# A change to a kernel

A Trainium2 kernel in raw Bass. Each change is traced through the code before it is run; then its result is given, and at the end why.

## The inputs

From the reference program:

~~~python
D_MODEL = 1024
BATCH = 1
SEQ = 512
DEPTH = 1
CHUNK = 64
Q_BLOCK = 128
MEM_TOKENS = 256
D_MIX = D_MODEL
RWKV_HEAD = 64
RWKV_WIDTH = D_MIX // 2
RWKV_HEADS = RWKV_WIDTH // RWKV_HEAD
DECAY_LORA = 64
AAA_LORA = 64
GATE_LORA = 128
RWKV_COLS = 3 * RWKV_WIDTH + DECAY_LORA + AAA_LORA + GATE_LORA
GN_EPS = 64e-5
DIFF_WIDTH = D_MIX - RWKV_WIDTH
DIFF_HEADS = 4
DIFF_VDIM = DIFF_WIDTH // DIFF_HEADS
DIFF_QKDIM = DIFF_VDIM // 2
DIFF_COLS = 3 * DIFF_WIDTH
D_IN_TOTAL = RWKV_COLS + DIFF_COLS
MEM_HEADS = 4
MEM_HEAD_DIM = D_MODEL // MEM_HEADS
D_FF = 4 * D_MODEL
RMS_EPS = 1e-5
NEG_INF = -1e30
DEPTH_2 = 2
HEAD_DIM = 128
EPS = 1e-6
N_HEADS_A = 4
A_WIDTH = N_HEADS_A * HEAD_DIM
IDX_HEADS = 8
IDX_DIM = 64
IDX_TOPK_MAX = 256
N_HEADS_B = 4
GLA_DK = 64
GLA_DV = 128
GLA_GATE_RANK = 16
GLA_TAU = 16.0
B_WIDTH = N_HEADS_B * GLA_DV
N_HEADS_C = 8
C_WIDTH = N_HEADS_C * HEAD_DIM
SB_QBLOCK = 128
ROPE_THETA = 500000.0
ROPE_FRACTION = 4
D_FF_2 = 4 * D_MODEL
def setup_inputs(seed=0):
    out = dict(first_inputs(seed))
    for name, value in second_inputs(seed + 1).items():
        if name != "x":
            out[name + "_2"] = value
    return out
def setup_inputs(seed=0):
    import zlib
    import numpy as np
    out = dict(_drawn_inputs(seed))
    spreads = {}
    factors = {'a0': 2.705,
     'k_k': 2.719,
     'lnx_b': 4.222,
     'norm_mem_w': 6.081,
     'norm_src_w': 4.614,
     'gq_a_2': 8.0,
     'gk_a_2': 8.0,
     'g_gla_2': 6.909,
     'gq_c_2': 8.0,
     'gk_c_2': 8.0}
    for name, (base, spread) in spreads.items():
        noise = np.random.default_rng([zlib.crc32(name.encode()), seed]).standard_normal(out[name].shape)
        drawn = base * np.exp(spread * noise) if base else spread * noise
        out[name] = __import__('jax').numpy.asarray(drawn.astype(out[name].dtype))
    for name, factor in factors.items():
        out[name] = (out[name] * factor).astype(out[name].dtype)
    return out
~~~

## The kernel

This version passes the check below. Parts that the changes do not touch are left out, as marked.

~~~python
from contextlib import ExitStack
import math
import numpy as np
import concourse.bass as bass
from concourse import mybir
F32 = mybir.dt.float32
F32R = mybir.dt.float32r
ACT = mybir.ActivationFunctionType
ALU = mybir.AluOpType
AX = mybir.AxisListType
LN_EXP = "natural_log_exp_and_others"
P = 128
S = 512
KT = 8
TT = S // P
# ... lines 16 to 20 left out
STREAM = [("rwkv_lora", 2), ("rwkv_k", 4), ("rwkv_r", 4), ("rwkv_v", 4),
# ... lines 22 to 25 left out
          ("a_q", 4), ("a_k", 4), ("a_v", 4), ("b_v", 4), ("b_og", 4), ("out_ab", 8),
# ... lines 27 to 29 left out
UNIT = {}
UNITS = 0
for _name, _n in STREAM:
    UNIT[_name] = UNITS
    UNITS += _n
STREAM_UNITS = -(-UNITS // BODY) * BODY
AT, FETCH = {}, []
for _name, _n in STREAM:
    AT[_name] = len(FETCH)
    if _name != "misc":
        FETCH += range(UNIT[_name], UNIT[_name] + _n)
POSITIONS = len(FETCH)
def loads(u):
# ... lines 43 to 49 stand in the diff
FILL_ENDS = {}
_done = 0
for _p in FILL:
    _next = min(_done + FILL_SIZE[_p], MEM_MMS)
    FILL_ENDS[_p] = [*range(_done // 24, _next // 24)]
    _done = _next
assert _done == MEM_MMS
CONSTS = [("ones", 128), ("scalars", 8), ("ident", 128), ("eye64", 64), ("bd_ones", 128), ("center", 128), ("reset64", 512),
          ("m_strict", 64), ("m_incl", 64), ("m_low0", 64), ("m_up0", 64), ("m_up", 5 * 64),
          ("chunk_bias", 64),
# ... lines 60 to 64 left out
for _name, _n in CONSTS:
    CO[_name] = (N_CONST, _n)
    N_CONST += _n
# ... lines 68 to 76 left out
for _name, _n in VECS:
    VO[_name] = (N_VEC, _n)
    N_VEC += _n
# ... lines 80 to 142 left out
        self.sems, self.own, self.n, self.latest = sems, own, {}, None
    def inc(self, name=None):
        name = name or self.own
        self.n[name] = self.n.get(name, 0) + 1
        self.latest = (self.sems[name], self.n[name])
        return self.sems[name], 1
def build(nc, x_d, mem_d, w_d, c_d, v_d, out_d):
    ctx = ExitStack()
    with ctx:
# ... lines 152 to 167 left out
        AR, AR_PARTS = sb_both("AR", [P, NA, S])
# ... lines 169 to 171 left out
        PB = [ctx.enter_context(nc.psum_tensor(f"PB{i}", [P, S], F32)) for i in range(8)]
        names = ["w_used", "w_round", "w_split", "x_hi", "x_lo", "vt_ev", "vt_tr", "hid_sq", "hid_hi", "half_h", "act_step",
                 "dve_step", "mem_in", "c_in", "c_rest", "v_in", "stored", "norm_h", "norm_sq", "norm_acc", "norm_ms",
                 "norm_rs", "norm_out", "sq_used", "fin_sq", "fin_used", "fin_rs1", "fin_ms2", "fin_rs2", "rs_ab", "rs_tok", "rs_tok_ev",
                 "ev_act", "ev_dve", "c_ev", "lora_in", "kk_sq", "bonus_in", "prep_mm", "prep_act", "prep_dve", "sig_ready",
# ... lines 177 to 183 left out
                 "og_act", "gla_out", "g_ede", "ke_in", "ke_tr", "ke_ev", "kv2_mm", "sh_ev", "go_mm", "go_sq", "go_nm", "go_ln", "go_rs",
                 "go_ev", "c_sq", "c_nm", "c_rs", "c_sc", "c_rln", "c_abs", "c_exp", "c_l", "c_nl", "c_la", "c_prob"]
        sems = {n: ctx.enter_context(nc.semaphore(n)) for n in names}
# ... lines 187 to 237 left out
        def tile(t):
            return slice(t * P, (t + 1) * P)
# ... lines 240 to 242 left out
        TOKA, TOKB, TOKK, TOKV = ([pk(a, 1, 128) for a in ab] for ab in ((54, 63), (55, 56), (57, 58), (59, 60)))
# ... lines 244 to 259 left out
        SPLITS = {"mix": [53, 54, 55, 56, 57, 59, 60, 58], "src": None, "out": range(40, 48), "mem": [15, 16, 17, 18, 27, 28, 29, 30],
                  "mo": [23, 24, 25, 26, 37, 38, 39, 2], "mlp0": range(48, 56), "ab": [34, 56, 57, 58, 59, 60, 61, 62],
# ... lines 262 to 268 left out
        SPLIT_NO = {name: n for n, name in enumerate(SPLITS)}
# ... lines 270 to 277 left out
        QA, KA, VA = AR[:, 6:10, :], AR[:, 10:14, :], AR[:, 14:18, :]
        GQ, GK, GV, OG = AR[:, 18:20, :], AR[:, 20:22, :], AR[:, 22:26, :], AR[:, 26:30, :]
# ... lines 280 to 288 left out
        GKT = AR[:, 38:40, :].rearrange("p a (t n) -> p (a t) n", n=256)
        GSH = AR[:, 40:42, :].rearrange("p a (t n) -> p (a t) n", n=256)
        GSQ = AR[:, 44:48, :]
        APR, APT = AR[:, 35:37, :], AR[:, 38:40, :]
        IW = SM[:, 80:112].rearrange("p (t h) -> p t h", h=8)
        TOP = SM[:, 112:120]
        NGT = SM[:, 120:121]
        GQS, GCS = SM[:, 121:122], SM[:, 122:123]
        RSTOK, GFM, GLAST = SM[:, 124:128], SM[:, 128:136], SM[:, 136:144]
        VT = {"diff": 0, "mem": 4, "ab": 12, "c": 20}
# ... lines 299 to 306 stand in the diff
        INDEX_STEPS = [(t, h) for t in range(1, TT) for h in range(8)]
        def ab_bank(i):
            return 3 if i == 29 else i % 2 if i < 5 else (i - 1) % 2
# ... lines 310 to 316 stand in the diff
        CL, CN, CPR = (AR[:, a:a + 4, :] for a in (24, 28, 32))
        CR, CSQ, CRS = (AR[:, a:a + 2, :] for a in (36, 38, 40))
        CPT = AR[:, 42:46, :]
        C_ROUNDS = range(-4, 19)
        def PT_of(name):
            return {"diff": PT, "mem": MPT, "A": APT}[name]
        block = ctx.enter_context(nc.Block())
        @block.sync
        def _(sp):
            sp.dma_start(C[:, 0:FIRST_CONSTS], c_d[:, 0:FIRST_CONSTS]).then_inc(sems["c_in"], 16)
# ... lines 327 to 340 left out
            for u in range(RING, POSITIONS):
                sp.wait_ge(sems["w_used"], u - RING + 1)
                if u == AT["i_k"]:
                    for n, name in enumerate(("misc", "i_k")):
                        to = W[:, u % RING, :].rearrange("p (k n) -> p k n", n=P)[:, :, 64 * n:64 * n + 64]
                        of = w_d[UNIT[name], :, :].rearrange("p (k n) -> p k n", n=P)[:, :, 0:64]
                        sp.dma_start(to, of).then_inc(slot_loaded[u % RING], 16)
                    continue
                sp.dma_start(W[:, u % RING, :], w_d[FETCH[u], :, :]).then_inc(slot_loaded[u % RING], 16)
                if u == AT["out"] + RING - 1:
                    for k in range(0, KT, 2):
                        sp.dma_start(H[:, k:k + 2, :], x_d[:, k:k + 2, :]).then_inc(x_in[k // 2], 16)
                n = u - AT["mem_o"] - RING
# ... lines 354 to 361 left out
        def _(pool):
# ... lines 363 to 369 left out
            for u in range(1, POSITIONS):
                pool.wait_ge(slot_loaded[u % RING], loads(u))
                if u >= RING:
                    pool.wait_ge(sems["w_used"], u - RING + 1)
# ... lines 374 to 381 left out
        def _(act):
            A = Count(sems, "act_step")
            def f(out, in_, func, **k):
                return act.activation(out, in_, func, **k)
# ... lines 386 to 390 left out
            def split_residual(n, x, w, sq, acc):
                for k in range(KT):
                    act.wait_ge(sems["norm_h"], RES[n] + k + 1)
                    f(x_hi(x, k), H[:, k, :], ACT.Copy, scale=w(k)).then_inc(*A.inc("x_hi"))
# ... lines 395 to 397 left out
            def round_plane(x, k):
                f(x_hi(x, k), x_full(x, k), ACT.Copy).then_inc(*A.inc("x_hi"))
            def used(name, i):
                act.wait_ge(sems["w_used"], AT[name] + i + 1)
# ... lines 402 to 408 left out
            for n in range(KT // 2):
                act.wait_ge(x_in[n], 16)
                for k in (2 * n, 2 * n + 1):
                    f(x_hi("mix", k), H[:, k, :], ACT.Copy, scale=vec("norm_mix", k, k + 1)).then_inc(*A.inc("x_hi"))
# ... lines 413 to 421 left out
            for k in range(KT):
                f(x_hi("src", k), MT[:, k, :], ACT.Copy, scale=vec("norm_src", k, k + 1)).then_inc(*A.inc("x_hi"))
# ... lines 424 to 431 left out
            for p in range(4):
                for half, (dst, bias) in enumerate(((SIG, "w0"), (AG, "a0"))):
# ... lines 434 to 436 left out
            for p in range(4):
                act.wait_ge(sems["prep_mm"], 8 + p + 1)
                f(GT[:, p, :], PB[4 + p][:, :], ACT.Copy).then_inc(*A.inc("prep_act"))
# ... lines 440 to 450 left out
            def value_tokens_ev(m):
                act.wait_ge(sems["vt_tr"], VT["diff"] + m + 1)
                f(DV[:, m, :], PB[V_BANK[m]][:, :], ACT.Copy).then_inc(*A.inc("ev_act"))
            act.wait_ge(sems["kk_mul"], 4)
            def tr_evac(name, j, n, bank=0):
# ... lines 456 to 459 left out
                f(PT_of(name)[:, j % 2, 0:n * P], PB[bank][:, 0:n * P], ACT.Copy).then_inc(*A.inc("tr_ev"))
            steps = STEPS["diff"]
            for i in range(len(steps) + LAG + 1):
                if i < len(steps):
# ... lines 464 to 469 left out
                    for m, pr in enumerate((PR1, PR2)):
# ... lines 471 to 477 left out
                if 0 <= j < len(steps) and steps[j][1] == TT - 1:
                    h = steps[j][0]
                    act.wait_ge(sems["pv_mm"], j + 1)
                    f(HN[:, 4 + h, :], PB[2 + h % 2][:, :], ACT.Copy).then_inc(*A.inc("od_ev"))
            def tokens_ev(t, n, bank):
                act.wait_ge(sems["ch_tr"], 4 * t + n + 1)
                f((TOKA, TOKV, TOKB, TOKK)[n][t % 2], PB[bank][:, :].rearrange("p (a n) -> p a n", n=P), ACT.Copy)\
                    .then_inc(*A.inc("ch_trev"))
            def level_ev(t, l):
                act.wait_ge(sems["lv_tu"], 5 * t + l + 1)
                if l < 4:
                    f(AR[:, TU_[t % 2], :], PB[0][:, :], ACT.Copy).then_inc(*A.inc("lv_tev"))
                f(AR[:, TU_[t % 2] + 1, :], PB[2][:, :], ACT.Copy).then_inc(*A.inc("lv_uev"))
            def y_evict(t):
                act.wait_ge(sems["y_mm"], t + 1)
                for c in range(2):
                    o = t * P + 64 * c
                    f(HN[:, 0:4, o:o + 64], PB[5 + c][:, 0:256].rearrange("p (a n) -> p a n", n=64), ACT.Copy).then_inc(*A.inc("y_ev"))
# ... lines 496 to 508 left out
            for t in range(TT):
# ... lines 510 to 528 left out
                f(P1, PB[6][:, :].rearrange("p (a n) -> p a n", n=P), ACT.Copy).then_inc(*A.inc("p1_ev"))
                level_ev(t, 4)
                act.wait_ge(sems["ta_mm"], t + 1)
                for c in range(2):
                    f(TA[:, 4 * c:4 * c + 4, :], PB[4 + c][:, 0:256].rearrange("p (a n) -> p a n", n=64), ACT.Copy)\
                        .then_inc(*A.inc("ta_ev"))
                act.wait_ge(sems["w1_mm"], t + 1)
                f(W1, PB[2][:, :].rearrange("p (a n) -> p a n", n=P), ACT.Copy, scale=-1.0).then_inc(*A.inc("w1_ev"))
# ... lines 537 to 553 left out
            for m in range(8):
                act.wait_ge(sems["vt_tr"], VT["mem"] + m + 1)
                f(MV[:, :, tile(m)], PB[4 + m % 4][:, 0:MEM].rearrange("p (t n) -> p t n", t=2), ACT.Copy).then_inc(*A.inc("ev_act"))
# ... lines 557 to 565 left out
            for i in range(len(steps) + PIPE):
# ... lines 567 to 572 left out
                if i >= PIPE:
                    h, t = steps[i - PIPE]
                    act.wait_ge(sems["pv_mm"], b + i - PIPE + 1)
                    f(MO[:, 2 * h:2 * h + 2, tile(t)], PB[2 + (i - PIPE) % 2][:, 0:MEM].rearrange("p (j n) -> p j n", j=2), ACT.Copy)\
# ... lines 577 to 583 left out
            def mlp(n):
                for half in range(2):
                    done = 32 * n + 16 * half
                    for j in range(16):
# ... lines 588 to 590 left out
                        f(MAH[:, j, :], RL[:, j % 2, :], ACT.Copy).then_inc(sems["hid_hi"], 1)
            mlp(0)
            for k in range(KT):
                act.wait_ge(sems["norm_h"], RES[N_FINAL] + k + 1)
                f(x_hi("ab", k), H[:, k, :], ACT.Copy, scale=GFM[:, k:k + 1]).then_inc(*A.inc("x_hi"))
# ... lines 596 to 609 left out
            def token_rs(n):
                act.wait_ge(sems["rs_tok"], n + 1)
                f(RSTOK, PB[4][:, 0:TT], ACT.Copy).then_inc(*A.inc("rs_tok_ev"))
                act.wait_ge(*A.latest)
            def scaled_tokens(dst, bank):
                for t in range(TT):
                    ins = f(dst[:, tile(t)], PB[bank][:, tile(t)], ACT.Copy, scale=RSTOK[:, t:t + 1])
                ins.then_inc(*A.inc("ev_act"))
            def head_rstd(j, bank, out, done, nm, nr, base):
                act.wait_ge(sems[nm], j + 1)
                if j >= 2:
                    act.wait_ge(sems[done], base + j - 1)
                f(out, PB[bank][:, :], ACT.Ln, scale=1.0 / P, bias=sc("eps2")).then_inc(*A.inc())
                act.wait_ge(*A.latest)
# ... lines 624 to 630 stand in the diff
                if i - 1 in V_AT:
                    n = V_AT.index(i - 1)
                    act.wait_ge(sems["vt_tr"], VT["ab"] + n + 1)
                    scaled_tokens(v_plane(n), 2)
                if i < 5 or i in V_AT:
                    r = slice(64, P) if i == 4 else slice(0, P)
                    dst = IQ[:, i, :] if i < 4 else IK if i == 4 else v_plane(V_AT.index(i))
                    act.wait_ge(sems["w_used"], ab_used(i))
                    f(dst[r], PB[ab_bank(i)][r, :], ACT.Copy).then_inc(*A.inc("ev_act" if i < 5 else "vt_ev"))
                if i == 26:
                    for n in range(2):
# ... lines 642 to 647 stand in the diff
                    for p in range(2):
                        act.wait_ge(sems["gate_in"], p + 1)
                        f(GE[1][:, p, :], GE[0][:, p, :], ACT.Abs).then_inc(*A.inc())
                    act.wait_ge(*A.latest)
                    f(GE[1], GE[1], ACT.Exp, scale=-1.0).then_inc(*A.inc())
                    act.wait_ge(*A.latest)
                    f(GE[1], GE[1], ACT.Ln, bias=sc("one")).then_inc(*A.inc("gate_ln"))
                if 8 <= i < 12:
                    for n in range(6 * (i - 8), 6 * (i - 8) + 6):
                        w = (INDEX_STEPS[n][0] + 1) * P
                        act.wait_ge(sems["idx_mm"], n + 1)
                        f(PB[4 + n % 4][:, 0:w], PB[4 + n % 4][:, 0:w], ACT.Relu, scale=0.125).then_inc(*A.inc("idx_r"))
                if i in QK_AT:
                    j = QK_AT.index(i)
                    if j >= 2:
                        act.wait_ge(sems["a_mm"], j - 1)
                    act.wait_ge(sems["ev_dve"], EVD[i])
                    f(SQA[:, j % 2, :], rope_plane(5 + j), ACT.Square).then_inc(*A.inc("a_sq"))
                if i - 1 in QK_AT:
                    j = QK_AT.index(i - 1)
# ... lines 668 to 674 left out
                if i in LEVEL_AT and LEVEL_AT[i] == 7:
                    for x, n in enumerate(LEVEL_ORDER):
                        act.wait_ge(sems["lvl_mm"], 28 + x + 1)
                        dst, src = (v.rearrange("p (a n) -> p a n", n=P)[0:64, :, 64:P] for v in (ATT[:, n, :], PB[4 + n][:, :]))
                        f(dst, src, ACT.Copy).then_inc(*A.inc("lv_e"))
# ... lines 680 to 697 left out
            steps = STEPS["A"]
            b = BASE["A"]
            for i in range(len(steps) + PIPE):
                if 2 <= i < len(steps) + 2:
                    tr_evac("A", i - 2, steps[i - 2][1] + 1, 2)
                if i < len(steps):
                    w = (steps[i][1] + 1) * P
                    act.wait_ge(sems["sc_max"], b + i + 1)
                    if i >= 2:
                        act.wait_ge(sems["tr_mm"], b + i - 1)
# ... lines 708 to 714 stand in the diff
                        round_plane("oab", 4 + h)
                if i >= PIPE:
                    h, t = steps[i - PIPE]
                    act.wait_ge(sems["pv_mm"], b + i - PIPE + 1)
                    f(HN[:, h, tile(t)], PB[3 + (i - PIPE) % 2][:, 0:P], ACT.Copy).then_inc(*A.inc("o_ev"))
                    if t == TT - 1:
                        act.wait_ge(sems["o_ev"], 16 + i - PIPE + 1)
                        round_plane("oab", h)
            split_residual(N_FFN0, "mlp1", lambda k: vec("g_ffn0", k, k + 1), RL, ACC)
            rstd(N_FFN0, "eps2")
# ... lines 725 to 730 left out
            def c_transposed(j):
# ... lines 732 to 735 left out
                f(CPT[:, j % 4, 0:w], PB[0][:, 0:w], ACT.Copy).then_inc(*A.inc("tr_ev"))
# ... lines 737 to 741 left out
            for r in C_ROUNDS:
# ... lines 743 to 770 left out
                if r % 2 == 0 and 2 <= r <= 16:
                    act.wait_ge(sems["vt_tr"], VT["c"] + r // 2)
                    scaled_tokens(CV[:, r // 2 - 1, :], 7)
                if r % 2 == 0 and hd < 8:
                    for c, x in enumerate((CQ, CK)):
# ... lines 776 to 781 left out
                if r % 2 and 1 <= r <= 15:
                    act.wait_ge(sems["w_used"], AT["c_in"] + c_unit(r // 2, 2) + 1)
                    f(CV[:, r // 2, :], PB[2][:, :], ACT.Copy).then_inc(*A.inc("vt_ev"))
# ... lines 785 to 788 left out
                if r >= 3:
                    h, t = steps[2 * r - 6]
                    act.wait_ge(sems["pv_mm"], b + 2 * r - 4)
                    f(CQ[:, h, t * P:(t + 2) * P], PB[1][:, 0:2 * P], ACT.Copy).then_inc(*A.inc("o_ev"))
# ... lines 793 to 799 left out
        def _(dve):
# ... lines 801 to 819 left out
            def split_residual(n, unit, bank, x, w, sq, acc, per=1):
                base = SPLIT_NO[x] * KT
                for k in range(KT + 1):
                    if k < KT:
                        dve.wait_ge(sems["w_used"], AT[unit] + per * (k + 1))
# ... lines 825 to 834 left out
            def hidden(n, half):
                done = 32 * n + 16 * half
                up = AT[f"up{n}{'ab'[half]}"]
                if half == 0:
                    dve.wait_ge(sems["norm_rs"], RS_DONE[RSN[n]])
                for j in range(17):
                    if j < 16:
                        dve.wait_ge(sems["w_used"], up + j + 1)
# ... lines 843 to 849 left out
            def mlp(n):
                hidden(n, 0)
                for k in range(KT):
                    dve.wait_ge(sems["w_used"], AT[f"down{n}a"] + 2 * (k + 1))
# ... lines 854 to 878 left out
            def shift(m, name=None):
                cur = PX[:, m, 1:PW]
                dve.wait_ge(sems["w_used"], AT["rwkv_lora"] + m + 1)
                tt(cur, PB[m % 4][:, :], RS0, ALU.mult).then_inc(*D.inc("ev_dve"))
# ... lines 883 to 922 left out
            for m in range(4):
                dve.wait_ge(sems["w_used"], AT["diff_q"] + m + 1)
                stt(DQ[:, m, :], PB[(14 + m) % 4][:, :], 0.125, RS0, ALU.mult, ALU.mult).then_inc(*D.inc("ev_dve"))
# ... lines 926 to 935 left out
            for p in range(4):
# ... lines 937 to 941 left out
                dve.wait_ge(sems["w_used"], AT["diff_k"] + p + 1)
                tt(DK[:, p, :], PB[(18 + p) % 4][:, :], RS0, ALU.mult).then_inc(*D.inc("ev_dve"))
# ... lines 944 to 948 left out
            def value_ev(m):
                dve.wait_ge(sems["w_used"], AT["diff_v"] + m + 1)
                tt(DV[:, m, :], PB[V_BANK[m]][:, :], RS0, ALU.mult).then_inc(*D.inc("vt_ev"))
            value_ev(0)
            steps = STEPS["diff"]
            for i in range(len(steps) + 2):
                if i < len(steps):
                    w = (steps[i][1] + 1) * P
                    dve.wait_ge(sems["sc_mm"], i + 1)
                    banks = [PB[4 + 2 * (i % 2)], PB[5 + 2 * (i % 2)]]
                    for pb in banks:
                        tt(pb[:, w - 64:w], pb[:, w - 64:w], cst("chunk_bias"), ALU.add).then_inc(*D.inc())
                    dve.wait_ge(*D.latest)
                    for m, pb in enumerate(banks):
# ... lines 963 to 987 left out
            def masked(t, name, plane, banks, mask):
                dve.wait_ge(sems[name + "_mm"], t + 1)
                for q in range(2):
                    tt(quads(AR[:, plane + q, :], 2), quads(PB[banks[q]][:, :], 2), pair_mask(mask), ALU.mult)\
# ... lines 992 to 1024 left out
            def mem_evict(m):
                dve.wait_ge(sems["w_used"], AT["mem_v"] + m + 1)
                dve.wait_ge(sems["norm_rs"], RS_DONE[N_SRC])
                pb = PB[1][:, 0:MEM]
                if m < 8:
                    tt(MV[:, :, tile(m)], pb.rearrange("p (t n) -> p t n", t=2), RSS.rearrange("p (t n) -> p t n", t=2), ALU.mult)\
                        .then_inc(*D.inc("vt_ev"))
# ... lines 1032 to 1087 left out
            def mem_query(m):
                dve.wait_ge(sems["norm_rs"], RS_DONE[N_MEM])
                dve.wait_ge(sems["w_used"], AT["mem_q"] + m + 1)
# ... lines 1091 to 1137 left out
            base = SPLIT_NO["ab"] * KT
            for k in range(KT + 1):
                if k < KT:
                    dve.wait_ge(sems["w_used"], AT["down0b"] + 2 * (k + 1))
                    tt(H[:, k, :], H[:, k, :], PB[6 + k % 2][:, :], ALU.add).then_inc(*D.inc("norm_h"))
                if k:
                    dve.wait_ge(sems["x_hi"], base + k)
                    stt(x_lo("ab", k - 1), H[:, k - 1, :], GFM[:, k - 1:k], x_hi("ab", k - 1).bitcast(F32), ALU.mult, ALU.subtract)\
# ... lines 1146 to 1168 left out
            def rope(j):
                cos, sin = (COSI, SINI) if j < 5 else (cst("cos_a"), cst("sin_a"))
                x = rope_plane(j)
                dve.wait_ge(sems["rope_mm"], j + 1)
                tt(PB[3][:, :], PB[3][:, :], sin, ALU.mult).then_inc(*D.inc())
                if j >= 5:
                    stt(x, x, GQS if j < 9 else vec("gk_a"), cos, ALU.mult, ALU.mult).then_inc(*D.inc())
                    dve.wait_ge(*D.latest)
                    tt(PB[3][:, :], PB[3][:, :], x, ALU.add).then_inc(*D.inc())
                    dve.wait_ge(*D.latest)
                    dve.wait_ge(sems["a_rs"], j - 4)
                    tt(x, PB[3][:, :], RA[:, (j - 5) % 2, :], ALU.mult).then_inc(*D.inc("rope_ev"))
                    return
                tt(x, PB[2][:, :] if j == 4 else x, cos, ALU.mult).then_inc(*D.inc())
                dve.wait_ge(*D.latest)
# ... lines 1184 to 1190 stand in the diff
            def final_scale(k):
                stt(H[:, k, :], H[:, k, :], vec("norm_final", k, k + 1), RS1, ALU.mult, ALU.mult).then_inc(*D.inc())
            for j in range(5):
                if j >= 3:
                    evict(2 + j)
                rope(j)
                if j < 4:
                    final_scale(2 * j)
                    final_scale(2 * j + 1)
                if j == 4:
# ... lines 1201 to 1203 left out
            evict(7)
# ... lines 1205 to 1217 left out
            for n, (t, h) in enumerate(INDEX_STEPS):
                w = (t + 1) * P
                if n % 6 == 0 and n < 18:
                    evict(8 + n // 6)
# ... lines 1222 to 1239 left out
            def topk_round(t, n):
                w = (t + 1) * P
                src = SCORE[:, t, 0:w] if n == 0 else WORK[:, 0:w]
                dve.wait_ge(*D.latest)
                dve.max(TOP, src).then_inc(*D.inc())
                dve.wait_ge(*D.latest)
                if n < 15:
                    dve.match_replace(WORK[:, 0:w], TOP, src, -3.0e38).then_inc(*D.inc())
                else:
                    topk_end(t)
            def topk_end(t):
# ... lines 1251 to 1253 left out
                ts(EQ[:, 0:w], s, thr, None, ALU.is_equal).then_inc(*D.inc())
                ts(s, s, thr, NEG, ALU.is_le, ALU.mult).then_inc(*D.inc())
                dve.wait_ge(*D.latest)
                dve.tensor_reduce(NGT, s, AX.X, ALU.add).then_inc(*D.inc())
                dve.tensor_tensor_scan(WORK[:, 0:w], cst("ones", 0, 1).to_broadcast([P, w]), EQ[:, 0:w], 0.0, ALU.mult, ALU.add)\
                    .then_inc(*D.inc())
                dve.wait_ge(*D.latest)
                ts(NGT, NGT, 1.0 / NEG, 128.5 - w, ALU.mult, ALU.add).then_inc(*D.inc())
                dve.wait_ge(*D.latest)
                stt(EQ[:, 0:w], WORK[:, 0:w], NGT, EQ[:, 0:w], ALU.is_le, ALU.mult).then_inc(*D.inc())
# ... lines 1264 to 1271 stand in the diff
                    mask = cst("gla_mask", 7 * P, 8 * P) if l == 0 else cst("gla_mask", (l - 1) * P, l * P)
                    for x, n in enumerate(LEVEL_ORDER if l < 7 else ()):
                        dve.wait_ge(sems["lvl_mm"], 4 * l + x + 1)
                        if l == 0:
                            dst, src = (v.rearrange("p (a n) -> p a n", n=P) for v in (ATT[:, n, :], PB[4 + n][:, :]))
                            tt(dst, src, mask.unsqueeze(1).to_broadcast([P, 4, P]), ALU.mult).then_inc(*D.inc("lvl_ev"))
                        else:
                            size = LEVELS[l]
                            dst, src = (v.rearrange("p (a g h n) -> p a g h n", a=4, h=2, n=size)[:, :, :, 1, :]
                                        for v in (ATT[:, n, :], PB[4 + n][:, :]))
# ... lines 1282 to 1288 left out
                            d_, s_, e_ = (v if l == 0 else v.rearrange("p a (g h n) -> p (a g) h n", h=2, n=size)[:, :, half, :]
                                          for v in (dst, src, GE[(l + 1) % 2]))
                            tt(d_, s_, e_, ALU.mult).then_inc(*D.inc("lv_in"))
                    else:
                        dve.wait_ge(sems["lvl_mm"], 32)
                        dve.wait_ge(sems["g_ede"], 1)
                        tt(GKE, GK, GED, ALU.mult).then_inc(*D.inc("ke_in"))
                        tt(GQE, GQ, GEB, ALU.mult).then_inc(*D.inc("ke_in"))
                    if l + 3 <= 8:
                        dve.wait_ge(sems["lv_in"], 2 * l + 2)
                        if l + 2 > 2:
# ... lines 1300 to 1306 stand in the diff
                dve.wait_ge(sems["kv2_mm"], max(t + 1, 2))
                bank, o = (6, 256 * t) if t < 2 else (7, 0)
                dve.wait_ge(sems["g_eb"], 1)
                if t == 0:
                    dve.tensor_copy(GSH[:, 1, :], PB[bank][:, o:o + 256]).then_inc(*D.inc("sh_ev"))
                else:
                    dve.wait_ge(*D.latest)
                    for p in range(2):
                        e = t * P + P - 1
                        stt(GSH[:, t + 1, p * P:(p + 1) * P], GSH[:, t, p * P:(p + 1) * P], GEB[:, p, e:e + 1],
# ... lines 1317 to 1322 stand in the diff
            def gla_gate(h):
                dve.wait_ge(sems["go_ev"], h + 1)
                dve.wait_ge(sems["og_act"], h + 1)
                tt(HN[:, 4 + h, :], GSQ[:, h, :], OG[:, h, :], ALU.mult).then_inc(*D.inc("gla_out"))
            steps = STEPS["A"]
            for i in range(len(steps) + 1):
                if i < len(steps):
                    h, t = steps[i]
                    w = (t + 1) * P
                    dve.wait_ge(sems["sc_mm"], BASE["A"] + i + 1)
# ... lines 1333 to 1337 left out
                    dve.wait_ge(*D.latest)
                    rd(nmax(i), pb[:, 0:w], ALU.max, negate=True).then_inc(*D.inc("sc_max"))
                if i:
                    j = i - 1
                    w = (steps[j][1] + 1) * P
                    dve.wait_ge(sems["sc_exp"], EXPB["A"] + j + 1)
                    dve.reciprocal(recip(j), psum_of(j)).then_inc(*D.inc())
                    dve.wait_ge(*D.latest)
                    ts(APR[:, j % 2, 0:w], APR[:, j % 2, 0:w], recip(j), None, ALU.mult).then_inc(*D.inc("prob"))
                if i == 1:
# ... lines 1348 to 1354 stand in the diff
                    gla_gate(3)
                j = i - PIPE - 1
                if 4 <= i < 8:
                    rest("oab", i, i - 4)
                if j >= 0 and steps[j][1] == TT - 1:
                    rest("oab", steps[j][0], 4 + steps[j][0])
            rest("oab", 3, 7)
            split_residual(N_FFN0, "out_ab", lambda k: OAB_BANK[k], "mlp1", lambda k: vec("g_ffn0", k, k + 1), RL, ACC)
            mlp(1)
            split_residual(N_MIX1, "down1b", lambda k: 6 + k % 2, "c", lambda k: vec("g_mix1", k, k + 1), RL, ACC, 2)
# ... lines 1365 to 1369 left out
            def c_evict(c, h):
                dve.wait_ge(sems["w_used"], AT["c_in"] + c_unit(h, c) + 1)
# ... lines 1372 to 1406 left out
            for k in range(KT):
                dve.wait_ge(sems["w_used"], AT["down2b"] + 2 * (k + 1))
                tt(H[:, k, :], H[:, k, :], PB[6 + k % 2][:, :], ALU.add).then_inc(*D.inc("norm_h"))
        @block.tensor
        def _(pe):
# ... lines 1412 to 1435 left out
            def project(n, bank0, ev, x, first=False, width=S, banks=4, evbase=0, norm=None):
                for m in range(n):
                    u = unit[0]
                    b = (bank0 + m) % banks
                    if first == "unit":
                        if m == 0:
                            first_unit(b, x, u, norm, width)
                        else:
                            take(b)
                            product(PB[b][:, :], weights(u, u), planes_of(x)).then_inc(*T.inc("w_used"))
                    else:
                        take(b)
                        product(PB[b][:, 0:width], weights(u, u), planes_of(x, 0, width)).then_inc(*T.inc("w_used"))
                    unit[0] += 1
                    free[b] = (ev, evbase + m + 1)
            def unit_part(bank, x, u, a, b):
# ... lines 1452 to 1464 left out
                if b == KT:
                    last.then_inc(*T.inc("w_used"))
            def to_tokens(bank, src, n, ev, tiles=TT):
                pe.wait_ge(sems["vt_ev"], n + 1)
                take(bank)
                for t in range(tiles):
                    last = tr(PB[bank][:, tile(t)], src(t))
                last.then_inc(*T.inc("vt_tr"))
                free[bank] = ("ev_act", ev)
# ... lines 1474 to 1484 left out
            def first_unit(bank, x, u, norm=None, width=S):
                take(bank)
                pe.wait_ge(sems["w_split"], u + 4)
                for wi, xi in ((0, 0), (1, 0), (0, 1)):
                    for n, k in enumerate(k_order(x)):
# ... lines 1490 to 1493 left out
                ins.then_inc(sems["w_used"], 1)
                if norm is not None:
                    norm_sum(norm)
            def token_scale():
                take(4)
                for t in range(TT):
                    last = mm(PB[4][:, t:t + 1], (RSAB if unit[0] < AT["c_in"] else RS)[:, tile(t)], cst("ident", 0, 1))
                last.then_inc(*T.inc("rs_tok"))
                free[4] = ("rs_tok_ev", 1 if unit[0] < AT["c_in"] else 2)
# ... lines 1503 to 1512 left out
            free[0] = ("ev_dve", 1)
            unit[0] += 1
            project(1, 1, "ev_dve", "mix", evbase=1)
            norm_sum(N_MIX)
            project(8, 2, "ev_dve", "mix", evbase=2)
# ... lines 1518 to 1521 left out
            project(4, 10, "ev_dve", "mix", evbase=10)
            pe.wait_ge(sems["c_rest"], 32)
            pe.wait_ge(sems["sig_ready"], 1)
            for n in range(2):
# ... lines 1526 to 1529 left out
                project(1, 14 + n, "ev_dve", "mix", first=False, evbase=14 + n)
            for p in range(4):
                prep(8 + p, vec("g_up", p * P, (p + 1) * P), PX[:, GD, 1:PW])
            project(2, 16, "ev_dve", "mix", first=False, evbase=16)
# ... lines 1534 to 1536 left out
            project(4, 18, "ev_dve", "mix", first=False, evbase=18)
# ... lines 1538 to 1540 left out
            def value_unit(m):
                project(1, V_BANK[m], "vt_ev", "mix", first=False, evbase=VT["diff"] + m, banks=8)
            def value_tokens(m):
                to_tokens(V_BANK[m], lambda t: DV[:, m, tile(t)], VT["diff"] + m, m + 1)
            value_unit(0)
            steps = STEPS["diff"]
            for i in range(len(steps) + LAG):
                if i < len(steps):
                    h, t = steps[i]
                    w = (t + 1) * P
                    if i == 0:
                        pe.wait_ge(sems["ev_dve"], 22)
# ... lines 1553 to 1574 left out
                if 0 <= j < len(steps):
# ... lines 1576 to 1578 left out
                    if t == 0:
                        pe.wait_ge(sems["ev_act"], 1 + h)
# ... lines 1581 to 1599 left out
            def chunk_products(t, name, banks, ev, *kinds):
                take(banks[0])
                take(banks[1])
                for e in range(4):
                    for k, (lhs, rhs, swap) in enumerate(kinds):
                        for c in range(2):
                            half = 1 - c if swap else c
                            for q in range(2):
                                r, o = slice(64 * q, 64 * q + 64), 256 * k + 64 * e
                                last = mm(PB[banks[q]][64 * half:64 * half + 64, o:o + 64], lhs(e, t)[r, 64 * c:64 * c + 64],
                                          rhs(e, t)[r, 64 * c:64 * c + 64])
                last.then_inc(*T.inc(name))
                free[banks[0]], free[banks[1]] = ev
# ... lines 1613 to 1741 left out
            def mem_ready(m):
                return ("vt_ev", VT["mem"] + m + 1) if m < 8 else ("mk_ev", m - 7)
            def fill(part):
                for n in range(filled[0], min(filled[0] + FILL_SIZE[part], MEM_MMS)):
                    m, j = divmod(n, 24)
                    u = AT["mem_v"] + m
# ... lines 1748 to 1757 left out
                    if j == 23:
                        ins.then_inc(*T.inc("w_used"))
# ... lines 1760 to 1840 left out
            for k in range(3):
                unit_part(OUT_BANK[k], "out", AT["out"] + k, 0, 4)
            evb = 4
            for m in range(8):
                to_tokens(4 + m % 4, lambda t: MV[:, t, tile(m)], VT["mem"] + m, evb + m + 1, 2)
            for k in range(3):
                unit_part(OUT_BANK[k], "out", AT["out"] + k, 4, KT)
                free[OUT_BANK[k]] = ("norm_h", RES[N_MEM] + k + 1)
            unit[0] += 3
            for k in range(3, 8):
                project(1, OUT_BANK[k], "norm_h", "out", first=False, evbase=RES[N_MEM] + k, banks=8)
            project(2, 6, "mq_ev", "mem", first="unit", banks=8, norm=N_MEM)
            steps = STEPS["mem"]
            b0 = BASE["mem"]
            for i in range(len(steps) + PIPE):
# ... lines 1856 to 1877 left out
                if j >= 0:
                    h, t = steps[j]
                    if j == 0:
                        pe.wait_ge(sems["ev_act"], EV2)
# ... lines 1882 to 1891 left out
                if i % 2 == 0 and i < 12:
                    project(1, 6 + i // 2 % 2, "mq_ev", "mem", first=False, evbase=2 + i // 2, banks=8)
            project(8, 0, "norm_h", "mo", first="unit", evbase=RES[N_MLP])
            def mlp(n, nxt):
                x = f"mlp{n}"
                for half in range(2):
                    done = 32 * n + 16 * half
                    up, down = AT[f"up{n}{'ab'[half]}"], AT[f"down{n}{'ab'[half]}"]
                    def up_unit(i, j):
# ... lines 1901 to 1910 left out
                        product(PB[j][:, :], w, planes_of(x)).then_inc(sems["w_used"], 1)
# ... lines 1912 to 1916 left out
                    def down_unit(i, m, g):
# ... lines 1918 to 1927 left out
                        product(PB[6 + m][:, :], w, lambda k: (MAH[:, g * KT + k, :], MAL[:, g * KT + k, :]), g == 0, g == 1)\
                            .then_inc(sems["w_used"], 1)
# ... lines 1930 to 1942 left out
            def rope_mm(j):
                if j < 5:
                    pe.wait_ge(sems["ev_act"], EV2 + j + 1)
                else:
                    pe.wait_ge(sems["ev_dve"], EVD[QK_AT[j - 5]])
# ... lines 1948 to 1956 left out
                mm(PB[3][:, :], cst("rope_i") if j < 5 else ROPE_Q if j < 9 else ROPE_K, rope_plane(j)).then_inc(*T.inc("rope_mm"))
                free[3] = ("rope_ev", j + 1)
            for i in range(29):
                if i == 7:
                    pe.wait_ge(sems["ev_dve"], EVD[5])
                if i in V_AT:
                    project(1, ab_bank(i), "vt_ev", "ab", first=False, evbase=VT["ab"] + V_AT.index(i), banks=2)
                elif i < 5:
                    project(1, i, "ev_act", "ab", first=False if i else "unit", evbase=EV2 + i, banks=2, norm=N_FINAL)
                elif i > 5:
                    project(1, ab_bank(i), "ev_dve", "ab", first=False, evbase=EVD[i] - 1, banks=2)
# ... lines 1968 to 1995 left out
                if i - 1 in QK_AT:
                    j = QK_AT.index(i - 1)
# ... lines 1998 to 2001 left out
                if i in LEVEL_AT:
# ... lines 2003 to 2005 left out
                    else:
                        pe.wait_ge(sems["ev_dve"], EVD[9])
# ... lines 2008 to 2020 left out
                if i - 2 in QK_AT:
                    rope_mm(5 + QK_AT.index(i - 2))
                if i - 1 in V_AT:
                    n = V_AT.index(i - 1)
                    to_tokens(2, lambda t: v_plane(n)[:, tile(t)], VT["ab"] + n, EV2 + 6 + n)
                if i == 26:
                    pe.wait_ge(sems["ke_in"], 2)
                    for n in range(2):
                        take(4 + n)
                        for e in range(4):
                            t, p = 2 * n + e // 2, e % 2
                            last = tr(PB[4 + n][:, tile(e)], GKE[:, p, tile(t)])
                            if e == 3:
# ... lines 2034 to 2040 stand in the diff
                        pe.wait_ge(sems["ke_ev"], t // 2 + 1)
                        for h in range(4):
                            r = slice(64 * (h % 2), 64 * (h % 2) + 64)
                            o = (256 * t if t < 2 else 0) + P * (h // 2)
                            last = mm(PB[6 + t // 2][r, o:o + P], GKT[:, t, h * 64:h * 64 + 64], GV[:, h, tile(t)])
                            if h == 3:
                                last.then_inc(*T.inc("kv2_mm"))
                    free[6] = free[7] = ("sh_ev", 3)
                if i == 28:
                    for h in range(4):
                        take(4 + h)
                        for t in range(TT):
                            th, e = t // 2, 2 * (t % 2) + h // 2
                            mm(PB[4 + h][:, tile(t)], GV[:, h, tile(t)], ATT[:, 2 * (h % 2) + th, tile(e)],
# ... lines 2055 to 2068 left out
                free[2 + h % 2] = ("go_ln", h + 1)
            pe.wait_ge(sems["rope_ev"], 13)
            steps = STEPS["A"]
            b0 = BASE["A"]
            for i in range(len(steps) + PIPE):
                if i < len(steps):
                    h, t = steps[i]
                    w = (t + 1) * P
                    b = i % 2
                    take(b)
# ... lines 2079 to 2085 stand in the diff
                if 2 <= i < len(steps) + 2:
                    j = i - 2
                    pe.wait_ge(sems["prob"], b0 + j + 1)
                    take(2)
                    for k in range(steps[j][1] + 1):
                        last = tr(PB[2][:, tile(k)], APR[:, j % 2, tile(k)])
                        if k == steps[j][1]:
                            last.then_inc(*T.inc("tr_mm"))
                    free[2] = ("tr_ev", b0 + j + 1)
                j = i - PIPE
# ... lines 2096 to 2101 stand in the diff
                        last = mm(PB[b][:, 0:P], VA[:, h, tile(k)], APT[:, j % 2, tile(k)], start=k == 0, stop=k == t)
                        if k == t:
                            last.then_inc(*T.inc("pv_mm"))
                    free[b] = ("o_ev", 16 + j + 1)
            for k in range(3):
                unit_part(OAB_BANK[k], "oab", AT["out_ab"] + k, 4, KT)
                free[OAB_BANK[k]] = ("norm_h", RES[N_FFN0] + k + 1)
            unit[0] += 3
            for k in range(3, 8):
                project(1, OAB_BANK[k], "norm_h", "oab", first=False, evbase=RES[N_FFN0] + k, banks=8)
# ... lines 2112 to 2127 left out
            for r in C_ROUNDS:
# ... lines 2129 to 2142 left out
                for j in (2 * r - 6, 2 * r - 5):
                    if j >= 0:
                        h, t = steps[j]
                        pe.wait_ge(sems["tr_ev"], b0 + j + 1)
                        pe.wait_ge(sems["ev_act"], EV3 + h + 1)
# ... lines 2148 to 2153 left out
                if r % 2 == 0 and 2 <= r <= 16:
                    hv = r // 2 - 1
                    to_tokens(7, lambda t: CV[:, hv, tile(t)], VT["c"] + hv, EV3 + hv + 1)
                if r % 2 == 0 and hd < 8:
                    project(2, 2, "c_ev", "c", first=False if hd else "unit", evbase=2 * hd, norm=N_MIX1)
                if r % 2 and hd < 8:
                    c_norm(0, hd)
                if r % 2 and 1 <= r <= 15:
                    project(1, 2, "vt_ev", "c", first=False, evbase=VT["c"] + r // 2)
                if r % 2 and hd < 8:
                    c_norm(1, hd)
                if r == 17:
                    unit_part(OC_BANK[0], "oc", AT["out_c"], 0, 3)
                if r == 18:
                    unit_part(OC_BANK[0], "oc", AT["out_c"], 3, 6)
# ... lines 2169 to 2171 left out
            unit_part(OC_BANK[1], "oc", AT["out_c"] + 1, 0, 6)
            for k in range(2):
                unit_part(OC_BANK[k], "oc", AT["out_c"] + k, 6, KT)
                free[OC_BANK[k]] = ("norm_h", RES[N_FFN1] + k + 1)
            unit[0] += 2
            for k in range(2, 8):
                project(1, OC_BANK[k], "norm_h", "oc", first=False, evbase=RES[N_FFN1] + k)
# ... lines 2179 to 2186 left out
def stream(i):
# ... lines 2188 to 2190 left out
    ab = {}
    o = 0
    for name, n in (("qa", 512), ("ka", 512), ("va", 512), ("iq", 512), ("ik", 64), ("iw", 8),
                    ("qb", 256), ("kb", 256), ("vb", 512), ("g", 16), ("og", 512)):
        ab[name] = w_ab[:, o:o + n]
        o += n
    misc = np.zeros((w_ab.shape[0], P), w_ab.dtype)
    misc[:, 0:16], misc[:, 32:40] = ab["g"], ab["iw"]
    parts = {
# ... lines 2200 to 2203 left out
        "a_q": ab["qa"], "a_k": ab["ka"], "a_v": ab["va"], "i_q": ab["iq"],
        "i_k": np.concatenate([ab["ik"], ab["ik"]], 1), "misc": misc, "b_q": ab["qb"], "b_k": ab["kb"],
        "b_v": ab["vb"], "b_og": ab["og"], "out_ab": i["w_out_ab_2"][0],
        "c_in": np.concatenate([w_c[:, c * 1024 + h * P:c * 1024 + (h + 1) * P] for h, c in c_order], 1), "out_c": i["w_out_c_2"][0]}
    for n, (up, down) in enumerate(((i["w_up"][0], i["w_down"][0]), (i["w_up_2"][0], i["w_down_2"][0]),
                                    (i["w_up_2"][1], i["w_down_2"][1]))):
        f = up.shape[1] // 2
        for half in range(2):
            parts[f"up{n}{'ab'[half]}"] = up[:, half * f:(half + 1) * f]
            parts[f"down{n}{'ab'[half]}"] = down[half * f:(half + 1) * f]
    out = np.zeros((STREAM_UNITS, P, KT * P), np.float32)
    for name, n in STREAM:
        out[UNIT[name]:UNIT[name] + n] = units(parts[name])
    return out
def vectors(i):
# ... lines 2219 to 2237 left out
    for n, key in enumerate(("lam_q1", "lam_q2", "lam_k1", "lam_k2")):
# ... lines 2239 to 2260 left out
~~~

## The check

Each version is built for the chip and then run in the instruction-level simulator with its race detector on. The run must end, and the outputs must be finite and agree with the reference within bounds. A version can fail by a data race, a semaphore race, a deadlock, NaN or inf, wrong values, a read of memory that it has not written, or a refusal by the build. The simulator fills memory that was never written with NaN and refuses most reads of bytes that still belong to an earlier tile.

## Change 1, to the kernel above

~~~diff
--- before.py
+++ after.py
@@ -43,7 +43,11 @@
     return 16 * (u // RING + 1) + (16 if u >= AT["i_k"] and u % RING == AT["i_k"] % RING else 0)
 for _n in range(8):
     FETCH[AT["a_q"] + 2 * _n] = UNIT["a_q"] + _n
-    FETCH[AT["a_q"] + 2 * _n + 1] = UNIT["a_v"] + _n
+    if _n < 7:
+        FETCH[AT["a_q"] + 2 * _n + 1] = UNIT["a_v"] + (_n + 4) % 8
+for _n in range(4):
+    FETCH[AT["a_q"] + 15 + _n] = UNIT["b_og"] + _n
+FETCH[AT["a_q"] + 19] = UNIT["a_v"] + 3
 MEM_UNITS, MEM_MMS = 16, 16 * 24
 FILL = [(t, l, part) for t in range(4) for l in range(5) for part in "ab"] + ["tail0", "tail1", "tail2", "mean", "var", "end"]
 FILL_SIZE = {p: 12 if p[0] == 0 else 6 for p in FILL[:40]} | dict(zip(FILL[40:], (4, 4, 4, 24, 24, 24)))
@@ -299,8 +303,8 @@
         OAB_BANK, OC_BANK = (5, 6, 7, 3, 0, 1, 2, 3), (2, 3, 0, 1, 2, 3, 0, 1)
         EV2 = 12
         EV3 = EV2 + 13
-        QK_AT, V_AT = range(10, 26, 2), range(11, 26, 2)
-        EVD = {i: n + 23 for n, i in enumerate([*range(5, 10), *QK_AT, *range(26, 30)])}
+        QK_AT, V_AT = range(10, 26, 2), [*range(11, 24, 2), 29]
+        EVD = {i: n + 23 for n, i in enumerate([*range(5, 10), *QK_AT, *range(25, 29)])}
         LEVELS = [None, 1, 2, 4, 8, 16, 32, 64]
         LEVEL_AT = {11 + 2 * l: l for l in range(8)}
         LEVEL_ORDER = (0, 2, 1, 3)
@@ -310,7 +314,7 @@
         def ab_used(i):
             return AT["i_q"] + i + (i < 5)
         def v_plane(n):
-            return VA[:, n, :] if n < 4 else GV[:, n - 4, :]
+            return GV[:, n, :] if n < 4 else VA[:, n - 4, :]
         def rope_plane(j):
             return IQ[:, j, :] if j < 4 else IK if j == 4 else QA[:, j - 5, :] if j < 9 else KA[:, j - 9, :]
         CQ, CK, CV = AR[:, 0:8, :], AR[:, 8:16, :], AR[:, 16:24, :]
@@ -624,7 +628,7 @@
                 f(out, out, ACT.Exp, scale=-0.5).then_inc(*A.inc(nr))
             def gate(i):
                 act.wait_ge(sems["ev_dve"], EVD[i])
-                f(OG[:, i - 26, :], OG[:, i - 26, :], ACT.Silu).then_inc(*A.inc("og_act"))
+                f(OG[:, i - 25, :], OG[:, i - 25, :], ACT.Silu).then_inc(*A.inc("og_act"))
             for i in range(29):
                 if i == 10:
                     token_rs(0)
@@ -642,6 +646,8 @@
                         act.wait_ge(sems["ke_tr"], n + 1)
                         f(GKT[:, 2 * n:2 * n + 2, :], PB[4 + n][:, :].rearrange("p (t n) -> p t n", n=256), ACT.Copy)\
                             .then_inc(*A.inc("ke_ev"))
+                if i == 26:
+                    gate(25)
                 if i >= 26:
                     gate(i)
                 if i == 7:
@@ -708,7 +714,10 @@
                     f(APR[:, i % 2, 0:w], PB[i % 2][:, 0:w], ACT.Exp, bias=nmax(i), accum_out=psum_of(i))\
                         .then_inc(*A.inc("sc_exp"))
                 if i == 2:
-                    gate(29)
+                    act.wait_ge(sems["w_used"], ab_used(29))
+                    f(v_plane(7), PB[3][:, :], ACT.Copy).then_inc(*A.inc("vt_ev"))
+                    act.wait_ge(sems["vt_tr"], VT["ab"] + 8)
+                    scaled_tokens(v_plane(7), 2)
                 if i == 3 or i == 4:
                     for h in (2 * i - 6, 2 * i - 5):
                         act.wait_ge(sems["gla_out"], h + 1)
@@ -1184,7 +1193,7 @@
                 tt(x, PB[3][:, :], x, ALU.add).then_inc(*D.inc("rope_ev"))
             def evict(i):
                 dst, s_ = ((MISC, 1.0) if i == 5 else (GQ[:, i - 6, :], 0.125) if i < 8 else (GK[:, i - 8, :], 1.0) if i < 10 else
-                           (rope_plane(5 + QK_AT.index(i)), 1.0) if i in QK_AT else (OG[:, i - 26, :], 1.0))
+                           (rope_plane(5 + QK_AT.index(i)), 1.0) if i in QK_AT else (OG[:, i - 25, :], 1.0))
                 dve.wait_ge(sems["w_used"], ab_used(i))
                 r = slice(0, 64) if i == 5 else slice(0, P)
                 stt(dst[r], PB[ab_bank(i)][r, :], s_, RSAB[r], ALU.mult, ALU.mult).then_inc(*D.inc("ev_dve"))
@@ -1264,8 +1273,9 @@
                 dve.wait_ge(*D.latest)
                 stt(s, EQ[:, 0:w], -NEG, s, ALU.mult, ALU.add).then_inc(*D.inc())
             rounds = [(t, n) for t in range(1, TT) for n in range(16)]
+            ROUNDS_TO = (0, 3, 6, 9, 12, 15, 17, 20, 23, 26, 29, 32, 33, 35, 38, 40, 42)
             for i in range(11, 27):
-                if i in QK_AT or i == 26:
+                if i in QK_AT or i >= 25:
                     evict(i)
                 if i in LEVEL_AT:
                     l = LEVEL_AT[i]
@@ -1300,7 +1310,7 @@
                             rel(l + 2, GE[l % 2])
                 if i - 2 in QK_AT:
                     rope(5 + QK_AT.index(i - 2))
-                for t, n in rounds[3 * (i - 11):3 * (i - 11) + 3]:
+                for t, n in rounds[ROUNDS_TO[i - 11]:ROUNDS_TO[i - 10]]:
                     topk_round(t, n)
             evict(27)
             for t in range(3):
@@ -1317,6 +1327,8 @@
                             PB[bank][:, o + p * P:o + (p + 1) * P], ALU.mult, ALU.add)\
                             .then_inc(*D.inc("sh_ev" if p else None))
             evict(28)
+            for t, n in rounds[ROUNDS_TO[16]:]:
+                topk_round(t, n)
             def gla_norm(h):
                 dve.wait_ge(sems["go_rs"], h + 1)
                 stt(GSQ[:, h, :], PB[4 + h][:, :], vec("g_gla"), GSQ[:, h, :], ALU.mult, ALU.mult).then_inc(*D.inc("go_ev"))
@@ -1348,7 +1360,6 @@
                     for h in range(4):
                         gla_norm(h)
                 if i == 2:
-                    evict(29)
                     for h in range(3):
                         gla_gate(h)
                 if i == 3:
@@ -2034,7 +2045,7 @@
                                 last.then_inc(*T.inc("ke_tr"))
                         free[4 + n] = ("ke_ev", n + 1)
                 if i == 27:
-                    pe.wait_ge(sems["ev_act"], EV3)
+                    pe.wait_ge(sems["ev_act"], EV3 - 4)
                     for t in range(3):
                         if t == 0 or t == 2:
                             take(6 + t // 2)
@@ -2079,7 +2090,9 @@
                     mm(PB[b][:, 0:w], QA[:, h, tile(t)], KA[:, h, 0:w]).then_inc(*T.inc("sc_mm"))
                     free[b] = ("sc_exp", EXPB["A"] + i + 1)
                 if i == 1:
-                    project(1, 3, "ev_dve", "ab", first=False, evbase=EVD[29] - 1, banks=8)
+                    project(1, 3, "vt_ev", "ab", first=False, evbase=VT["ab"] + 7, banks=8)
+                if i == 3:
+                    to_tokens(2, lambda t: v_plane(7)[:, tile(t)], VT["ab"] + 7, EV3)
                 if i >= 7:
                     n = i - 7
                     unit_part(OAB_BANK[n // 4], "oab", AT["out_ab"] + n // 4, n % 4, n % 4 + 1)
@@ -2096,6 +2109,8 @@
                 if j >= 0:
                     h, t = steps[j]
                     pe.wait_ge(sems["tr_ev"], b0 + j + 1)
+                    if t == 0:
+                        pe.wait_ge(sems["ev_act"], EV3 - 3 + h)
                     b = 3 + j % 2
                     take(b)
                     for k in range(t + 1):
~~~

### Trace

1. The hunks, in order:
- FETCH: the odd positions after `a_q` are re-pointed. b_v comes first, then a_v 0..2, then b_og at +15..+18 and a_v 3 at +19.
- `V_AT` and `EVD`: units 25..28 become the gate units and 29 becomes a value unit.
- `v_plane`: n<4 is now GV and n>=4 is VA.
- ACT `gate`: OG index `i - 25`.
- ACT adds `gate(25)` at i=26.
- ACT attention loop, i==2: `gate(29)` gives way to a PB[3] copy, a `vt_tr` wait and `scaled_tokens(v_plane(7), 2)`.
- DVE `evict`: OG index `i - 25`.
- DVE loop: evicts at `i >= 25`, and rounds are sliced by `ROUNDS_TO`. The last rounds run after `evict(28)`, and `evict(29)` goes.
- PE, i==27: `EV3` becomes `EV3 - 4`.
- PE attention: the i==1 unit is now freed by `vt_ev`, a `to_tokens` into bank 2 is added at i==3, and `ev_act` is waited at t==0 of each head.

2. Weight order. The five STREAM groups from `a_q` have four units each, and `a_q` stands at i=10.
- n=0..3 gives UNIT a_v+4..7, which is b_v 0..3, at i=11,13,15,17.
- n=4..6 gives a_v 0..2 at i=19,21,23.
- Position +14 stays a_k 3 at i=24, and +15..+18 are b_og 0..3 at i=25..28.
- +19 is `UNIT["a_v"] + 3` at i=29.

`V_AT` is 11,13,...,23,29, eight entries. `v_plane` sends n=0..3 to GV 0..3 and n=4..7 to VA 0..3. Every unit meets its own plane.

3. Counts of `ev_dve`. `EVD` gives 5→23, 9→27, 10→28, 24→35, 25→36, 26→37, 27→38, 28→39. DVE evicts 24, then 25 and 26 in its loop, then `evict(27)` and `evict(28)`. The total is 39 as before. PE passes `EVD[i] - 1` as evbase, so bank 0 after i=25 frees at 36, and i=27 takes it at that value. Unit 25 itself takes bank 0 from i=23, whose free is `vt_ev` 12+7=19; ACT copies it at i=23. No count slips.

4. Counts of `ev_act`. EV2=12 and the five index units bring it to 17. Value n then gives 18+n, so GV 0..3 complete at 18..21, VA 0..3 at 22..25, and EV3=25. The wait `EV3 - 4` is 21, which is GV 3, all that `mm(PB[6 + t // 2]..., GV[:, h, ...])` needs. The PV wait `EV3 - 3 + h` is 22+h, which is VA h.

Does t==0 come first in each head? The code treats `t == TT - 1` as a head's end, both in `round_plane("oab", h)` and in `rest`. That indicates ascending t, although the STEPS definition is left out.

5. Did the stronger wait, 25 at i==27, also protect something else? The i==28 products read ATT, whose last pieces ACT copies with `lv_e` in iteration 25. The old count 25 came at ACT i=26, after those copies. PE still waits `ke_ev`, `t // 2 + 1`, in i==27, and ACT increments `ke_ev` at i=26, also after `lv_e`. The Trainium skill calls ScalarE's queue strict FIFO, so `ke_ev` 2 stands after the four copies. The GLA DVE-written pieces are behind `ke_in` 2. The lowered wait loses no protection seen here.

6. Gates. ACT at i=26 runs `ke_ev`, gate(25), gate(26); then gate(27) and gate(28) on the next two trips. They need `ev_dve` 36..39. Could gate(28) block the evict that feeds it? `evict(28)` follows the three `kv2_mm` waits on DVE. PE issues those at i=27 after `ke_ev` and `ev_act` 21, both already past on ACT. Then `w_used` for unit 28 comes from PE i=28, whose bank 1 needs `ev_dve` 37. The chain is acyclic. `og_act` reaches 4, so `gla_gate(3)` is met at h+1=4 without the removed gate(29).

7. Attention trips.
- PE i=0 takes bank 0 (`ev_dve` 38) and i=1 takes bank 1 (39). Both are evicted before DVE's loop.
- PE i=1 then projects unit 29 into bank 3 and sets free[3] to (`vt_ev`, 20).
- PE i=2 scores step 2 in bank 0 after its first exp and transposes j=0 into bank 2 after `prob`.
- ACT i=2 evacuates bank 2 with `tr_evac` and does its exp. It then waits for `w_used` AT+29, since +19 is position AT+28. It copies PB[3] to VA 3 (`vt_ev` 20) and waits `vt_tr` 20.
- PE i=3 scores step 3 into bank 1 after exp 1, already done on ACT. It enters `to_tokens`: `vt_ev` n+1=20 is met, bank 2 is free at the first A `tr_ev`, also met, and the transposes give `vt_tr` 20.
- ACT wakes and `scaled_tokens` gives `ev_act` 25.
- PE j=1 takes bank 2 at `ev_act` 25, then transposes.

No circular wait appears. DVE i=2 needs only score 3 and exp 2. The first PV into bank 3 is held by `take(3)` on `vt_ev` 20, and it follows the copy.

8. New operands. ACT reads PSUM and writes SBUF, which it may do. PE transposes VA planes exactly as for other values. RSTOK is set by `token_rs(0)` at i=10, and the visible next setter is for the C phase. VT["c"]=20 equals 12+8, so later `vt_ev` and `vt_tr` counts continue. `vt_ev` has increments from both engines, so ACT's `A.latest` after it would carry a local count. The added code waits explicitly on `vt_tr`, and `scaled_tokens` then sets the latest to `ev_act`, so no local count is used.

9. Top-k. `ROUNDS_TO` has 17 entries, from 0 to 42; sixteen loop trips use indices 0..15 and 1..16. First slice 0:3, middle 15:17 at i=16, last 40:42 at i=26, then 42:48 after `evict(28)`. All 48 rounds run once in order; round 47 is t=3, n=15 and calls `topk_end(3)`. Each round begins with `dve.wait_ge(*D.latest)`; after `evict(28)` that is `ev_dve` 39, incremented by an instruction later in DVE's order than round 41. Is the final bias write ordered before the t=3 score step? It increments DVE's step counter, and step 0 reaches `dve.wait_ge(*D.latest)` before its maximum; the exact mask lines are left out.

10. Lifetimes. WORK and EQ now live past the writes of OG 1..3, and evict(25) precedes the level-7 work of that trip. GV is also filled from i=11 instead of i=19. The definitions of WORK, EQ, SCORE and the level operand planes are left out. The printed planes QA 6:10, KA 10:14, VA 14:18, GQ 18:20, GK 20:22, GV 22:26, OG 26:30, APR 35:37, GKT 38:40, GSH 40:42 and GSQ 44:48 are disjoint among themselves. No printed line shows an overlap, so no failure can be built on it.

11. Forecast. No fault follows from the printed lines. The riskiest new access is the transpose of VA 3 into bank 2 between attention evacuations. It is closed by `pe.wait_ge(sems["vt_ev"], n + 1)`, the `take` of bank 2 and `free[bank] = ("ev_act", ev)`. The remaining doubt is an unseen alias of the top-k scratch or level planes, which would be a race. The version is expected to pass.

Verdict before the run: it passes the check (chance of passing: 77 in 100).

### Result

The version passed the check. It also gave the right result on a Trainium2 chip.

## Why change 1 passed

A near version deadlocked:

~~~text
DeadlockException: Deadlock detected!
simulate(): machine quiescent with 22 timeline(s) still parked — deadlock:
  core 0 I-15261: parked on SemWait { wait: SyncWait { sync_type: semaphore, id: 132, ant_name: Some("ev_act"), wait_mode: sem_ge_imm, wait_value: Some(25), wait_reg: None }, receive_overhead_ns: 29 }
  core 0 I-2052: parked on SemWait { wait: SyncWait { sync_type: semaphore, id: 255, ant_name: Some("slot_loaded3"), wait_mode: sem_ge_imm, wait_value: Some(656), wait_reg: None }, receive_overhead_ns: 8 }
[cut]
~~~

From that version to this one:

~~~diff
--- before.py
+++ after.py
@@ -717,5 +717,4 @@
                     act.wait_ge(sems["w_used"], ab_used(29))
                     f(v_plane(7), PB[3][:, :], ACT.Copy).then_inc(*A.inc("vt_ev"))
-                if i == 3:
                     act.wait_ge(sems["vt_tr"], VT["ab"] + 8)
                     scaled_tokens(v_plane(7), 2)
~~~

The easiest place to break is PSUM bank 2 in the attention loop. At PE `i == 3`, `to_tokens(2, ...)` transposes VA plane 3 and sets bank 2 free at `ev_act` 25 (`EV3`). In the same trip PE takes bank 2 again for `j = 1` before issuing the transposes that raise `tr_mm`.

ACT must therefore raise `ev_act` to 25 before it waits for that `tr_mm`. It does: `act.wait_ge(sems["vt_tr"], VT["ab"] + 8)` and `scaled_tokens(v_plane(7), 2)` stand in the `i == 2` block. That block follows step 0's `tr_evac` and step 2's exp, and precedes trip 3's `tr_evac("A", 1, ...)`. The wait itself is safe, because PE needs only `vt_ev` 20, the first A `tr_ev` and an earlier exp to reach those transposes.

The near version put both lines under `if i == 3:`, after trip 3's `tr_evac`. ACT then waits for the `j = 1` transposes, while PE waits for `ev_act` 25, which only ACT's later lines raise. The message shows I-15261 parked on `ev_act` 25, likely PE's take of bank 2. The `slot_loaded3` wait for 656 is likely a consequence. The rule comes from the code: each engine runs its own stream in order, so this cycle cannot clear.

The trace in hindsight. Step 7 decided it: it ordered ACT's `scaled_tokens` before PE's second take of bank 2, and named `ev_act` 25. The near version's run confirms that this count is the critical one.

Two false steps. Step 7 says "DVE i=2 needs only score 3 and exp 2". At `i == 2` the code also calls `gla_gate` for h = 0..2, which waits for `go_ev` up to 3 and `og_act` up to 3. Step 6 already has `og_act` reaching 4, so the conclusion stands. Step 10 says that no printed line shows an overlap, but its list omits `APT`, which is printed as `AR[:, 38:40, :]`, the planes of `GKT`; PE issues the products that read `GKT` at i=27, before the attention transposes whose results fill `APT`, and the change leaves that order as it was.

Step 10 rested on left-out definitions of WORK, EQ, SCORE and the level planes; step 4 on the unseen STEPS; step 9 on unseen mask lines. The pass settles these for the checker, and the separate chip run gave the right result.

To carry over. When a transpose-and-evacuate pair is inserted into a PSUM bank that a pipelined loop already cycles, check that the evacuating engine issues the new evacuation before its next wait on the loop's own use of that bank.
